# Final RMS norm reworked: output tail split between the Scalar and Vector engines, with new bank order and semaphores

A Trainium2 kernel in raw Bass, reviewed for correctness before it was run.

## The reference

~~~python
import math
import jax, jax.numpy as jnp
from jax import lax
import numpy as np
D_MODEL = 1024
BATCH = 1
SEQ = 256
DEPTH = 1
BLOCK = 128
A_GROUPS = 4
A_GROUP_DIM = 128
A_WIDTH = A_GROUPS * A_GROUP_DIM
B_HEADS = 4
B_QK_DIM = 64
B_V_DIM = 2 * B_QK_DIM
B_QK_WIDTH = B_HEADS * 2 * B_QK_DIM
B_WIDTH = B_HEADS * B_V_DIM
C_HEADS = 8
C_HEAD_DIM = 64
C_WIDTH = C_HEADS * C_HEAD_DIM
N_BRANCHES = 3
GATE_WIDTH = N_BRANCHES * D_MODEL
IN_SPLITS = (A_WIDTH, A_WIDTH, B_QK_WIDTH, B_QK_WIDTH, B_WIDTH, C_WIDTH, C_WIDTH, C_WIDTH, GATE_WIDTH)
IN_WIDTH = 2 * A_WIDTH + 2 * B_QK_WIDTH + B_WIDTH + 3 * C_WIDTH + GATE_WIDTH
N_EXPERTS = 16
N_GROUPS = 4
EXPERTS_PER_GROUP = N_EXPERTS // N_GROUPS
TOP_K = 2
D_FF_EXPERT = 512
EPS = 1e-6
kernel_name = "hybrid_gated_gmlp_diffattn_stickbreak_groupmoe"
def rms_norm(x, g):
    xf = x.astype(jnp.float32)
    y = xf * lax.rsqrt(jnp.mean(xf * xf, axis=-1, keepdims=True) + EPS)
    return (y * g.astype(jnp.float32)).astype(x.dtype)
def alibi_slopes(n):
    start = 2.0 ** (-8.0 / n)
    return jnp.asarray([start ** (i + 1) for i in range(n)], dtype=jnp.float32)
def chunked_spatial_gating(u, v, w_s, b_s, g_v):
    bsz, seq, _ = u.shape
    u = jax.nn.gelu(u)
    v = rms_norm(jax.nn.gelu(v), g_v)
    vc = v.reshape(bsz, seq // BLOCK, BLOCK, A_GROUPS, A_GROUP_DIM)
    causal = jnp.tril(jnp.ones((BLOCK, BLOCK), dtype=bool))
    w = jnp.where(causal[None], w_s, 0).astype(v.dtype)
    mixed = jnp.einsum('gts,bcsgd->bctgd', w, vc) + b_s.T.astype(v.dtype)[None, None, :, :, None]
    return u * mixed.reshape(bsz, seq, A_WIDTH)
def diff_attention(q, k, v, lam, slopes):
    bsz, seq = q.shape[:2]
    nb = seq // BLOCK
    scale = B_QK_DIM ** -0.5
    qb = jnp.moveaxis(q.reshape(bsz, nb, BLOCK, B_HEADS, 2, B_QK_DIM), 1, 0)
    key_pos = jnp.arange(seq)
    def one_block(args):
        qblk, i = args
        q_pos = i * BLOCK + jnp.arange(BLOCK)
        dist = (q_pos[:, None] - key_pos[None, :]).astype(jnp.float32)
        s = jnp.einsum('bqhmd,bkhmd->bhmqk', qblk, k).astype(jnp.float32) * scale
        s = s - slopes[None, :, None, None, None] * dist
        s = jnp.where(dist >= 0, s, -jnp.inf)
        p = jax.nn.softmax(s, axis=-1)
        a = p[:, :, 0] - lam * p[:, :, 1]
        return jnp.einsum('bhqk,bkhe->bqhe', a.astype(v.dtype), v)
    out = lax.map(one_block, (qb, jnp.arange(nb)))
    return jnp.moveaxis(out, 0, 1).reshape(bsz, seq, B_HEADS, B_V_DIM)
def stick_breaking_attention(q, k, v):
    bsz, seq = q.shape[:2]
    nb = seq // BLOCK
    scale = C_HEAD_DIM ** -0.5
    qb = jnp.moveaxis(q.reshape(bsz, nb, BLOCK, C_HEADS, C_HEAD_DIM), 1, 0)
    key_pos = jnp.arange(seq)
    def one_block(args):
        qblk, i = args
        q_pos = i * BLOCK + jnp.arange(BLOCK)
        strict = q_pos[:, None] > key_pos[None, :]
        z = jnp.einsum('bqhd,bkhd->bhqk', qblk, k).astype(jnp.float32) * scale
        log_beta = jax.nn.log_sigmoid(z)
        log_keep = jnp.where(strict, log_beta - z, 0.0)
        after = lax.cumsum(log_keep, axis=3, reverse=True) - log_keep
        a = jnp.where(strict, jnp.exp(log_beta + after), 0.0)
        return jnp.einsum('bhqk,bkhd->bqhd', a.astype(v.dtype), v)
    out = lax.map(one_block, (qb, jnp.arange(nb)))
    return jnp.moveaxis(out, 0, 1).reshape(bsz, seq, C_WIDTH)
def hybrid_mixer(xn, w_in, w_s, b_s, g_v, diff_lambda, subln_g, w_up_a, w_up_b, w_up_c, w_out, lambda_init):
    bsz, seq, _ = xn.shape
    proj = xn @ w_in
    points, acc = [], 0
    for width in IN_SPLITS[:-1]:
        acc += width
        points.append(acc)
    ua, va, qb, kb, vb, qc, kc, vc, gl = jnp.split(proj, points, axis=-1)
    y_a = chunked_spatial_gating(ua, va, w_s, b_s, g_v)
    lamp = diff_lambda.astype(jnp.float32)
    lam = jnp.exp(jnp.sum(lamp[0] * lamp[1])) - jnp.exp(jnp.sum(lamp[2] * lamp[3])) + lambda_init
    o_b = diff_attention(qb.reshape(bsz, seq, B_HEADS, 2, B_QK_DIM),
                         kb.reshape(bsz, seq, B_HEADS, 2, B_QK_DIM),
                         vb.reshape(bsz, seq, B_HEADS, B_V_DIM),
                         lam, alibi_slopes(B_HEADS))
    y_b = (rms_norm(o_b, subln_g) * (1.0 - lambda_init)).reshape(bsz, seq, B_WIDTH)
    y_c = stick_breaking_attention(qc.reshape(bsz, seq, C_HEADS, C_HEAD_DIM),
                                   kc.reshape(bsz, seq, C_HEADS, C_HEAD_DIM),
                                   vc.reshape(bsz, seq, C_HEADS, C_HEAD_DIM))
    g = jax.nn.sigmoid(gl.reshape(bsz, seq, N_BRANCHES, D_MODEL))
    merged = g[:, :, 0] * (y_a @ w_up_a) + g[:, :, 1] * (y_b @ w_up_b) + g[:, :, 2] * (y_c @ w_up_c)
    return merged @ w_out
def grouped_moe(xn, router_w, router_bias, w1, w3, w2):
    bsz, seq, d = xn.shape
    xt = xn.reshape(-1, d)
    aff = jax.nn.sigmoid((xt @ router_w).astype(jnp.float32))
    sel = aff + router_bias.astype(jnp.float32)
    grouped = sel.reshape(-1, N_GROUPS, EXPERTS_PER_GROUP)
    group_score = lax.top_k(grouped, TOP_K)[0].sum(-1)
    best = jnp.argmax(group_score, axis=-1)
    cand = jnp.take_along_axis(grouped, best[:, None, None], axis=1)[:, 0]
    _, local = lax.top_k(cand, TOP_K)
    idx = best[:, None] * EXPERTS_PER_GROUP + local
    w = jnp.take_along_axis(aff, idx, axis=1)
    w = w / jnp.sum(w, axis=-1, keepdims=True)
    gate = jnp.sum(jax.nn.one_hot(idx, N_EXPERTS, dtype=jnp.float32) * w[..., None], axis=1)
    h = jax.nn.silu(jnp.einsum('td,edf->tef', xt, w1)) * jnp.einsum('td,edf->tef', xt, w3)
    h = h * gate[:, :, None].astype(h.dtype)
    y = jnp.einsum('tef,efd->td', h, w2)
    return y.reshape(bsz, seq, d)
def setup_inputs(seed: int = 0) -> dict:
    key = jax.random.key(seed)
    ks = jax.random.split(key, 20)
    f32 = jnp.float32
    resid = (2 * DEPTH) ** -0.5
    nrm = lambda k, shape, s: jax.random.normal(k, shape, dtype=f32) * s
    return {
        "x": nrm(ks[0], (BATCH, SEQ, D_MODEL), 1.0),
        "norm_mix_gain": 1.0 + nrm(ks[1], (DEPTH, D_MODEL), 0.02),
        "w_in": nrm(ks[2], (DEPTH, D_MODEL, IN_WIDTH), D_MODEL ** -0.5),
        "gmlp_w_s": nrm(ks[3], (DEPTH, A_GROUPS, BLOCK, BLOCK), BLOCK ** -0.5),
        "gmlp_b_s": 1.0 + nrm(ks[4], (DEPTH, A_GROUPS, BLOCK), 0.02),
        "gmlp_v_gain": 1.0 + nrm(ks[5], (DEPTH, A_WIDTH), 0.02),
        "diff_lambda": nrm(ks[6], (DEPTH, 4, B_QK_DIM), 0.1),
        "diff_subln_gain": 1.0 + nrm(ks[7], (DEPTH, B_V_DIM), 0.02),
        "w_up_a": nrm(ks[8], (DEPTH, A_WIDTH, D_MODEL), A_WIDTH ** -0.5),
        "w_up_b": nrm(ks[9], (DEPTH, B_WIDTH, D_MODEL), B_WIDTH ** -0.5),
        "w_up_c": nrm(ks[10], (DEPTH, C_WIDTH, D_MODEL), C_WIDTH ** -0.5),
        "w_out": nrm(ks[11], (DEPTH, D_MODEL, D_MODEL), D_MODEL ** -0.5 * resid),
        "norm_ffn_gain": 1.0 + nrm(ks[12], (DEPTH, D_MODEL), 0.02),
        "router_w": nrm(ks[13], (D_MODEL, N_EXPERTS), D_MODEL ** -0.5),
        "router_bias": nrm(ks[14], (N_EXPERTS,), 0.01),
        "moe_w1": nrm(ks[15], (DEPTH, N_EXPERTS, D_MODEL, D_FF_EXPERT), D_MODEL ** -0.5),
        "moe_w3": nrm(ks[16], (DEPTH, N_EXPERTS, D_MODEL, D_FF_EXPERT), D_MODEL ** -0.5),
        "moe_w2": nrm(ks[17], (DEPTH, N_EXPERTS, D_FF_EXPERT, D_MODEL), D_FF_EXPERT ** -0.5 * resid),
        "final_gain": 1.0 + nrm(ks[18], (D_MODEL,), 0.02),
    }
def reference(x, norm_mix_gain, w_in, gmlp_w_s, gmlp_b_s, gmlp_v_gain, diff_lambda, diff_subln_gain,
              w_up_a, w_up_b, w_up_c, w_out, norm_ffn_gain, router_w, router_bias,
              moe_w1, moe_w3, moe_w2, final_gain):
    for l in range(DEPTH):
        lambda_init = 0.8 - 0.6 * math.exp(-0.3 * l)
        h = x + hybrid_mixer(rms_norm(x, norm_mix_gain[l]), w_in[l], gmlp_w_s[l], gmlp_b_s[l], gmlp_v_gain[l],
                             diff_lambda[l], diff_subln_gain[l], w_up_a[l], w_up_b[l], w_up_c[l], w_out[l],
                             lambda_init)
        x = h + grouped_moe(rms_norm(h, norm_ffn_gain[l]), router_w, router_bias,
                            moe_w1[l], moe_w3[l], moe_w2[l])
    return rms_norm(x, final_gain)
_drawn_inputs = setup_inputs
def setup_inputs(seed=0):
    import zlib
    import numpy as np
    out = dict(_drawn_inputs(seed))
    spreads = {}
    factors = {'norm_mix_gain': 2.781,
     'gmlp_b_s': 19.294,
     'gmlp_v_gain': 27.903,
     'final_gain': 24.51,
     'diff_lambda': 5.671,
     'diff_subln_gain': 64.0,
     'norm_ffn_gain': 8.0,
     'router_bias': 4.012}
    for name, (base, spread) in spreads.items():
        noise = np.random.default_rng([zlib.crc32(name.encode()), seed]).standard_normal(out[name].shape)
        drawn = base * np.exp(spread * noise) if base else spread * noise
        out[name] = __import__('jax').numpy.asarray(drawn.astype(out[name].dtype))
    for name, factor in factors.items():
        out[name] = (out[name] * factor).astype(out[name].dtype)
    return out
~~~

## The kernel before

This version passed the check below.

Parts that the change does not touch are left out, as marked.

~~~python
from contextlib import ExitStack
import concourse.bass as bass
import concourse.mybir as mybir
F32 = mybir.dt.float32
F32R = mybir.dt.float32r
I32 = mybir.dt.int32
ALU = mybir.AluOpType
ACT = mybir.ActivationFunctionType
AX = mybir.AxisListType
P = 128
EPS = 1e-6
LAMBDA_INIT = 0.8 - 0.6
MASKED = -1e30
def trunk(nc, x, norm_mix_gain, w_in, gmlp_w_s, gmlp_b_s, gmlp_v_gain, diff_lambda, diff_subln_gain,
          w_up_a, w_up_b, w_up_c, w_out, norm_ffn_gain, router_w, router_bias,
          moe_w1, moe_w3, moe_w2, final_gain, out):
    T, D = x.shape[1], x.shape[2]
    TT, KD = T // P, D // P
    NG = gmlp_w_s.shape[1]
    AW = NG * P
    BH, BQ = 4, 64
    CH, CD = 8, 64
    E = router_w.shape[1]
    EG = 4
    NGR = E // EG
    F = moe_w1.shape[3]
    KF = F // P
    PAIRS = E // 2
    J = 64
    STRIP = P // 4
    ROWS = 2 * P
    STRIPS = ((0, 0, 1, 1), (0, 0, 0, 1))
    FIRST, LEFT = 4, E - 4
    MAIN = 1 + LEFT // 4
    ROUNDS = 16
    W3 = 3 * P
    B_SCALE, C_SCALE = BQ ** -0.5, CD ** -0.5
    SLOPES = [(2.0 ** (-8.0 / BH)) ** (i + 1) for i in range(BH)]
    RING, MIX_RING, HI_RING = 8, 4, 4
    W1_SLOTS, W2_SLOTS, W3_SLOTS = ((7, 6), (2, 4)), (5, 1), ((0, 3), (8, 9))
    CW = 512
    UA, VA, QB, KB, VB, QC, KC, VC = range(8)
    PROJ = [QB, KB, VB, QC, KC, VC, VA, UA]
    BRANCHES = [("B", 10, w_up_b), ("C", 12, w_up_c), ("A", 8, w_up_a)]
    w_in_v = w_in[0].rearrange("(k p) n -> p k n", p=P)
    w_out_v = w_out[0].rearrange("(k p) n -> p k n", p=P)
    BY_ROWS = (VA, VB, VC)
# ... lines 48 to 52 left out
    NC = len(chunks)
    HALF = CW // 2
    NQ = 2 * len(PROJ)
    SETS = 2 * len(BRANCHES)
    OUT0 = NQ + 3 * SETS
    NU = OUT0 + 4
# ... lines 59 to 74 left out
    TIMELINE = [("proj", (0, 0)), ("proj", (0, 1)), ("proj", (1, 0)), ("proj", (1, 1)), ("ws_turn", 0),
# ... lines 76 to 101 left out
    with ExitStack() as ctx:
        def sb(name, shape, dt=F32):
            return ctx.enter_context(nc.sbuf_tensor(name, shape, dt))
        def sem(name):
            return ctx.enter_context(nc.semaphore(name))
        base = (nc.sbuf_base + 31) // 32 * 32
        ring_slab = sb("ring_slab", [P, RING * 4096 + 8192 + 4 * D + 2 * AW + 2 * 4096])
        SLOT = 4096 * 4
# ... lines 110 to 120 left out
        WORK = RING * SLOT
# ... lines 122 to 132 left out
        LATE = V + 8 * AW
# ... lines 134 to 195 left out
        YA, XA, XB, YB, ROUNDS_ROW = range(5)
# ... lines 197 to 199 left out
        bank = ctx.enter_context(nc.psum_tensor("bank", [P, 8, 512], F32))
        PJ, UP, SC, TR, OV = 0, 2, 4, 6, 7
# ... lines 202 to 205 left out
        ld_x = [sem(f"ld_x{a}") for a in range(TT)]
        ld_gain, ld_small, ld_ws, ld_final, first_half = (
            sem(n) for n in ("ld_gain", "ld_small", "ld_ws", "ld_final", "first_half"))
        consts_pool, consts_dve = sem("consts_pool"), sem("consts_dve")
        ident_ready, rw_scaled = sem("ident_ready"), sem("rw_scaled")
        pool_step = sem("pool_step")
        ws_masked = sem("ws_masked")
        bias_scaled, bias_masked = sem("bias_scaled"), sem("bias_masked")
        act_stat, dve_stat = sem("act_stat"), sem("dve_stat")
        head_mean, head_rs, head_diag = sem("head_mean"), sem("head_rs"), sem("head_diag")
        gain_turned, gain_ready = sem("gain_turned"), sem("gain_ready")
        turned = sem("turned")
        turn_taken_a, turn_taken_d = sem("turn_taken_a"), sem("turn_taken_d")
        ws_turned, wsT_ready = sem("ws_turned"), sem("wsT_ready")
        w_hi_first, w_hi_ready, w_lo_ready = sem("w_hi_first"), sem("w_hi_ready"), sem("w_lo_ready")
        y_hi_done = {name: sem("y_hi_done_" + name) for name in "BCA"}
        y_lo_done = {name: sem("y_lo_done_" + name) for name in "BCA"}
        proj_done = sem("proj_done")
        pj_taken = [sem("pj_taken0"), sem("pj_taken1")]
        b_scored, b_max, b_exp, b_comb, b_diff, b_turned, b_turn_taken = (
            sem(n) for n in ("b_scored", "b_max", "b_exp", "b_comb", "b_diff", "b_turned", "b_turn_taken"))
        b_ov, b_ov_a, b_ov_d, b_normed, b_nturned = (
            sem(n) for n in ("b_ov", "b_ov_a", "b_ov_d", "b_normed", "b_nturned"))
        c_scored, c_z, c_sp, c_summed, c_lo, c_prob, c_ov = (
            sem(n) for n in ("c_scored", "c_z", "c_sp", "c_summed", "c_lo", "c_prob", "c_ov"))
        c_abs = sem("c_abs")
        a_gelu, a_vn, a_mixed, a_biased, a_ready = (
            sem(n) for n in ("a_gelu", "a_vn", "a_mixed", "a_biased", "a_ready"))
        gate_ready, up_done, up_taken, merged = (sem(n) for n in ("gate_ready", "up_done", "up_taken", "merged"))
        merged_turned, merged_hi_ready, merged_lo_ready = (
            sem(n) for n in ("merged_turned", "merged_hi_ready", "merged_lo_ready"))
        out_done, h_ready, rows_ready = sem("out_done"), sem("h_ready"), sem("rows_ready")
        turned2, turn2_a, turn2_d = (sem(n) for n in ("turned2", "turn2_a", "turn2_d"))
        h_hi_done, h_lo_done = sem("h_hi_done"), sem("h_lo_done")
        nrs_ready, left_done, right_done = sem("nrs_ready"), sem("left_done"), sem("right_done")
        routed, aff_exp, masked, chosen_ready, pos_done, planned = (
            sem(n) for n in ("routed", "aff_exp", "masked", "chosen_ready", "pos_done", "planned"))
        stored = sem("stored")
        rs_diag_ready, rs_rows_done, rs_rows_ready = (sem(n) for n in ("rs_diag", "rs_rows", "rs_rows_ready"))
        sel_ready, gated_ready, counts_taken, filled, xg_a, xg_d = (
            sem(n) for n in ("sel", "gated", "counts_taken", "filled", "xg_a", "xg_d"))
        w1_half, w1_done, w3_half, w3_done, w2_half = (
            sem(n) for n in ("w1_half", "w1_done", "w3_half", "w3_done", "w2_half"))
        cols_done, cols_ready, selT_ready, silu_ready, he_ready, he_turned, heT_ready = (
            sem(n) for n in ("cols_done", "cols", "selT", "silu", "he", "he_turned", "heT"))
        slot_diag_ready, w_diag_ready, slot_rows_done, w_rows_done, slot_rows_ready, w_rows_ready = (
            sem(n) for n in ("slot_diag", "w_diag", "slot_rows_done", "w_rows_done", "slot_rows", "w_rows"))
        y_done, ye_a, ye_d = (sem(n) for n in ("y_done", "ye_a", "ye_d"))
        sel_step, rows_step = sem("sel_step"), sem("rows_step")
        def full_at(i):
            return slot_full[i % MIX_RING], 16 * (i // MIX_RING + 1)
        def unit_at(q):
            return (first_half, 16) if q == 0 else full_at(unit_chunk(q)[0])
        def unit_read(q):
            if q < NQ:
                return proj_done, q + 1
            if q < OUT0:
                s, r = (q - NQ) // 3, (q - NQ) % 3
                return (up_done, 2 * s + 2) if r == 2 else (proj_done, NQ + 2 * s + r + 1)
            return out_done, TT * (q - OUT0 + 1)
        def hi_at(q):
            return (w_hi_first, 1) if q == 0 else (w_hi_ready, q)
        def part_of(tensor, q):
            c, how, h = unit_chunk(q)
            chunk = tensor[:, c % MIX_RING, :].rearrange("p (k n) -> p k n", k=4 if how == "up" else KD)
            if how == "rows":
                return chunk[:, h * 4:(h + 1) * 4, :]
            n = chunk.shape[2] // 2
            return chunk[:, :, h * n:(h + 1) * n]
        def raw(q):
            return part_of(ring, q)
        def lo(q):
            return part_of(ring_lo, q)
        def hi(q):
            return w_hi[q % HI_RING][:, :].rearrange("p (k n) -> p k n", k=raw(q).shape[1])
        SS, MS, RS, NRS = 0, 8, 16, 20
        LAMP, LAME, NLAM = 24, 26, 28
        NMAX, SUM, COEF = 32, 40, 48
        SSB, MSB, RSB = 56, 64, 72
        SSV, MSV, RSV = 80, 82, 84
        COLS, SLOTS, SLOT0, GATES = 100, 104, 108, 110
        MIX_GAIN, LAST_SS = 116, 124
        def col(c, n=1):
            return st[:, c:c + n]
        def set_banks(s):
            return (PJ, UP) if s % 2 == 0 else (SC, TR)
        def out_bank(n):
            return UP if n == 0 else SC
        def turn_bank(a):
            return TR if a == 0 else PJ
        mix_scratch = diffT[:, :, :].rearrange("p m n -> p (m n)")[:, 0:AW]
        sub_gain_scaled = st[:, 90:91]
        def proj_dst(c, half):
            dst = {UA: uT, VA: va, QB: qbT, KB: kbT, VB: vb, QC: qcT, KC: kcT, VC: vc}[PROJ[c]]
            return dst[:, half, :] if PROJ[c] in BY_ROWS else dst[:, 2 * half:2 * half + 2, :]
        def bank_view(c, half):
            b = bank[:, PJ + half, :]
            return b if PROJ[c] in BY_ROWS else b.rearrange("p (h t) -> p h t", t=T)
        def slot_at(j):
            return ring[:, j, :] if j < RING else late_slots[j - RING][:, :]
        def last_round(eng):
            eng.wait_ge(planned, 1)
            return eng.value_load(plan[0:1, ROUNDS_ROW, 1:2], min_val=MAIN - 1, max_val=ROUNDS - 2)
        def fills(m, y, i):
            return 4 * m + 2 * y + i + 5
        def block_order(tensor, n, a):
            q = CW // KD
            return tensor[:, a, :].rearrange("p (k q) -> p q k", k=KD)[:, n * q:(n + 1) * q, :]
        def row_order(n, a):
            return h_sb[:, a, n * CW:(n + 1) * CW].rearrange("p (q k) -> p q k", k=KD)
        def z_banks(y):
            return (7, 6) if y else (6, 7)
        block = ctx.enter_context(nc.Block())
        @block.sync
        def _(sp):
# ... lines 321 to 344 left out
            for i in range(NC):
# ... lines 346 to 361 left out
                if i == 0:
                    sp.dma_start(dst[:, :, 0:HALF], chunks[i][:, :, 0:HALF]).then_inc(first_half, 16)
                    sp.dma_start(dst[:, :, HALF:CW], chunks[i][:, :, HALF:CW]).then_inc(slot_full[0], 16)
                else:
                    sp.dma_start(dst, chunks[i]).then_inc(slot_full[i % MIX_RING], 16)
# ... lines 367 to 407 left out
            pass_w1(2, 1, next_y)
            for b, read in enumerate((w3_half, w3_done)):
                sp.wait_ge(read, 2)
                side_w3(b, 1, 0, next_y)
            pass_w2(2, next_x)
            for b in range(2):
                side_w3(b, 1, 1, next_y)
            last = sp.value_load(plan[0:1, ROUNDS_ROW, 1:2], min_val=MAIN - 1, max_val=ROUNDS - 2)
            with sp.Fori(1, last) as m:
                next_x = experts((XA, XB), m + 1)
                pass_w1(2 * m + 1, 0, next_x)
                this_y, next_y = experts((YA, YB), m), experts((YA, YB), m + 1)
                pass_w2(2 * m + 1, this_y)
                for b in range(2):
                    load_pair(b, W3_SLOTS[0], moe_w3, next_x, w3_in[0])
                pass_w1(2 * m + 2, 1, next_y)
                pass_w2(2 * m + 2, next_x)
                for b in range(2):
                    load_pair(b, W3_SLOTS[1], moe_w3, next_y, w3_in[1])
            this_y = experts((YA, YB), last)
            sp.wait_ge(w1_done, 2 * last + 1)
            sp.dma_start(gain, final_gain.partition_broadcast(P)).then_inc(ld_final, 16)
            pass_w2(2 * last + 1, this_y)
            for a in range(TT):
                for b in range(2):
                    half = slice(b * CW, (b + 1) * CW)
                    sp.wait_ge(rows_ready, 2 * a + b + 1)
                    sp.dma_start(out[0, a * P:(a + 1) * P, half], xn[:, a, half]).then_inc(stored, 16)
            sp.wait_ge(stored, 16 * 2 * TT)
        @block.gpsimd
        def _(pool):
            pool.memset(ident[:, :], 0.0).then_inc(pool_step, 1)
            pool.wait_ge(pool_step, 1)
            pool.affine_select(out=ident[:, :], in_=ident[:, :], compare_op=ALU.not_equal, fill=1.0, base=0,
                               pattern=[[-1, P]], channel_multiplier=1).then_inc(ident_ready, 1)
            pool.memset(ones[:, :], 1.0).then_inc(pool_step, 1)
            pool.memset(c_mask[:, :], 0.0).then_inc(pool_step, 1)
            pool.iota(dist_i[:, 0:P], pattern=[[-1, P]], base=0, channel_multiplier=1).then_inc(pool_step, 1)
            pool.iota(dist_i[:, P:W3], pattern=[[-1, 2 * P]], base=P, channel_multiplier=1).then_inc(pool_step, 1)
            pool.iota(iota_i[:, :], pattern=[[1, T + J]], base=0, channel_multiplier=0).then_inc(pool_step, 1)
            pool.wait_ge(pool_step, 6)
            pool.affine_select(out=from_here[:, :], in_=ones[:, :], compare_op=ALU.is_ge, fill=0.0, base=0,
                               pattern=[[-1, P]], channel_multiplier=1).then_inc(consts_pool, 1)
            pool.affine_select(out=before[:, :], in_=ones[:, :], compare_op=ALU.is_gt, fill=0.0, base=0,
                               pattern=[[1, P]], channel_multiplier=-1).then_inc(consts_pool, 1)
            for c in (0, 2):
                pool.affine_select(out=c_mask[:, c * P:(c + 1) * P], in_=c_mask[:, c * P:(c + 1) * P],
                                   compare_op=ALU.is_gt, fill=MASKED, base=0, pattern=[[1, P]],
                                   channel_multiplier=-1).then_inc(consts_pool, 1)
            pool.wait_ge(bias_scaled, BH)
            pool.affine_select(out=b_bias[:, :, 0:P], in_=b_bias[:, :, 0:P], compare_op=ALU.is_ge, fill=MASKED,
# ... lines 459 to 470 left out
        def _(act):
            def square_sum(src, dst, width):
                act.activation(scratch_of(width), src, ACT.Square, accum_out=dst).then_inc(act_stat, 1)
            def scratch_of(width):
                return scratch[:, 0:width]
            def sqrt(dst, src, need):
                act.wait_ge(dve_stat, need)
                act.activation(dst, src, ACT.Sqrt).then_inc(act_stat, 1)
            act.preload_act_table_set("sqrt_and_others")
            act.wait_ge(ld_x[0], 16)
            square_sum(h_sb[:, 0, :], col(SS), D)
            act.wait_ge(head_mean, 2)
            act.activation(col(RS), col(MS), ACT.Sqrt).then_inc(head_rs, 1)
            act.wait_ge(ld_x[1], 16)
            act.wait_ge(act_stat, 1)
            square_sum(h_sb[:, 1, :], col(SS + 1), D)
            sqrt(col(RS + 1), col(MS + 1), 2)
            act.wait_ge(gain_ready, 1)
            for k in range(KD):
                act.wait_ge(turned, k // 2 * 2 + 2)
                act.activation(x_hi[:, k, :], bank[:, SC + k // 2, k % 2 * T:(k % 2 + 1) * T], ACT.Copy,
                               scale=col(MIX_GAIN + k)).then_inc(turn_taken_a, 1)
            def split_hi(q):
                if q >= NU:
                    return
                act.wait_ge(*unit_at(q))
                if q >= HI_RING:
                    act.wait_ge(*unit_read(q - HI_RING))
                act.activation(hi(q), raw(q), ACT.Copy).then_inc(w_hi_ready, 1)
            for q in (1, 2):
                split_hi(q)
# ... lines 502 to 504 left out
            def proj(c, half):
# ... lines 506 to 509 left out
                act.wait_ge(proj_done, 2 * c + 1)
                act.activation(proj_dst(c, 0), bank_view(c, 0), ACT.Copy).then_inc(pj_taken[0], 1)
            def b_scores(h):
                q = h % 2
                act.wait_ge(b_max, h + 1)
                for m in range(2):
                    for blk, (lo, hi) in enumerate(((0, P), (P, W3))):
                        act.activation(prob[:, 2 * q + m, lo:hi], prob[:, 2 * q + m, lo:hi], ACT.Exp,
                                       bias=col(NMAX + 4 * q + 2 * blk + m),
                                       accum_out=col(SUM + 4 * q + 2 * blk + m)).then_inc(b_exp, 1)
                if h == 0:
                    act.wait_ge(dve_stat, 4)
                    act.activation(col(LAME, 2), col(LAMP, 2), ACT.Exp).then_inc(act_stat, 1)
            def b_turn(h):
                act.wait_ge(b_turned, h + 1)
                if h >= 2:
                    act.wait_ge(b_ov, h - 1)
                act.activation(diffT[:, h % 2, :], bank[:, TR, 0:W3], ACT.Copy).then_inc(b_turn_taken, 1)
            def b_values(h):
                act.wait_ge(b_ov_d, h + 1)
                for a in range(TT):
                    if h or a:
                        act.wait_ge(b_ov_a, TT * h + a)
                    act.activation(gate[:, 0, 0:P], o_b[:, a, h, :], ACT.Square,
                                   accum_out=col(SSB + BH * a + h)).then_inc(b_ov_a, 1)
            def b_norm(_):
                act.preload_act_table_set("sqrt_and_others")
                sqrt(col(RSB, TT * BH), col(MSB, TT * BH), 6)
                act.preload_act_table_set("natural_log_exp_and_others")
            def b_done(_):
                act.wait_ge(consts_dve, 5)
                for i, b in enumerate((TR, PJ)):
                    act.wait_ge(b_nturned, i + 1)
                    act.activation(y_hi["B"][:, 2 * i:2 * i + 2, :], bank[:, b, :].rearrange("p (h t) -> p h t", t=T),
                                   ACT.Copy, scale=sub_gain_scaled).then_inc(y_hi_done["B"], 1)
            def c_keep(h):
                act.wait_ge(c_z, h + 1)
# ... lines 547 to 550 left out
                act.wait_ge(c_abs, 3 * h + 1)
                act.activation(w, w, ACT.Exp, scale=-1.0).then_inc(c_abs, 1)
                act.wait_ge(c_abs, 3 * h + 2)
                act.activation(w, w, ACT.Ln, bias=1.0).then_inc(c_abs, 1)
# ... lines 555 to 557 left out
            def c_values(h):
                if h % 2:
# ... lines 560 to 563 left out
                    act.activation(y_hi["C"][:, t, :], bank[:, OV, (t % 2) * T:(t % 2 + 1) * T],
                                   ACT.Copy).then_inc(y_hi_done["C"], 1)
            def a_gelu_(_):
                for half in range(2):
# ... lines 568 to 573 left out
                for a in range(TT):
                    if a:
                        act.wait_ge(act_stat, 6)
                    act.activation(mix_scratch, va[:, a, :], ACT.Square,
                                   accum_out=col(SSV + a)).then_inc(act_stat, 1)
                act.preload_act_table_set("sqrt_and_others")
            def a_norm(_):
# ... lines 581 to 592 left out
            def ups(s):
                split_hi(set_unit(s, 2) + 3)
                if s == 2:
                    act.wait_ge(a_ready, TT)
                    act.activation(y_hi["A"][:, :, :], uT[:, :, :], ACT.Copy).then_inc(y_hi_done["A"], 1)
            def high_rows(n, a):
                act.wait_ge(h_ready, TT * n + a + 1)
                act.activation(block_order(h_hi, n, a), row_order(n, a), ACT.Copy).then_inc(h_hi_done, 1)
            def outs(j):
                split_hi(OUT0 + j + 3)
# ... lines 603 to 611 left out
            STEPS = {"proj": lambda i: proj(*i), "splits": splits, "b_scores": b_scores, "b_turn": b_turn,
# ... lines 613 to 618 left out
            def turned_rows(a):
                act.wait_ge(turned2, 2 * a + 1)
                act.activation(hT[:, 0:4, a * P:(a + 1) * P], bank[:, turn_bank(a), :].rearrange("p (k t) -> p k t", t=P),
                               ACT.Copy).then_inc(turn2_a, 1)
            act.preload_act_table_set("sqrt_and_others")
            for a in range(TT):
                act.wait_ge(h_ready, 3 + a)
                act.wait_ge(act_stat, 8 + a)
                act.activation(junk, h_sb[:, a, :], ACT.Square, accum_out=col(SS + a)).then_inc(act_stat, 1)
                if a == 0:
                    high_rows(1, 0)
# ... lines 630 to 635 left out
            for a in range(TT):
                act.activation(rt[:, 0, a * E:(a + 1) * E], bank[:, SC, a * E:(a + 1) * E], ACT.Exp,
                               scale=col(NRS + a)).then_inc(aff_exp, 1)
            act.wait_ge(rs_rows_done, 1)
            act.activation(col_rows[:, 1, :].rearrange("p (c t) -> p c t", c=2),
                           bank[:, 6, 0:T].unsqueeze(1).to_broadcast([P, 2, T]), ACT.Copy).then_inc(rs_rows_ready, 1)
            act.preload_act_table_set("silu_and_others")
            def gathered_rows(b, k, count):
# ... lines 644 to 648 left out
            def high_y(count, b, z):
                act.wait_ge(y_done, count)
                act.activation(ye_hi[:, b, :], bank[:, z, :], ACT.Copy).then_inc(ye_a, 1)
            def expert_pass(m, y, first=False, end=False):
                n = 2 * m + y
# ... lines 654 to 656 left out
                else:
                    act.wait_ge(cols_done, 1)
                    act.activation(col(COLS, 4), bank[:, 4, 0:4], ACT.Copy).then_inc(cols_ready, 2)
                act.wait_ge(w1_done, n + 1)
                act.wait_ge(cols_ready, n + 1)
                act.activation(silu, bank[:, z1, :], ACT.Silu, scale=col(COLS + 2 * y + 1)).then_inc(silu_ready, 1)
                if y and not end:
                    act.wait_ge(w3_half, 2 * m + 2)
                    gathered_rows(5, 2, fills(m, 0, 1))
                elif first:
                    act.wait_ge(slot_rows_done, 1)
                    act.activation(slot_rows, bank[:, 4, :], ACT.Copy).then_inc(slot_rows_ready, 1)
                act.wait_ge(he_turned, n + 1)
                act.activation(heT[:, :, :], bank[:, z1, :].rearrange("p (f j) -> p f j", j=P),
                               ACT.Copy).then_inc(heT_ready, 1)
                if y and not end:
                    gathered_rows(5, 6, fills(m, 1, 1))
                high_y(4 * m + 2 * y + 1, 0, z3)
            act.wait_ge(ld_small, 16 * 8)
            for i, b in enumerate((6, 7, 4, 5)):
                gathered_rows(b, 2 * i, i + 1)
            for y in range(2):
                expert_pass(0, y, True)
            last = last_round(act)
            with act.Fori(1, last) as m:
                for y in range(2):
                    expert_pass(m, y)
            for y in range(2):
                expert_pass(last, y, end=True)
            high_y(4 * last + 4, 1, z_banks(1)[0])
            act.preload_act_table_set("sqrt_and_others")
            for b, sums_done in enumerate((left_done, right_done)):
                act.wait_ge(sums_done, 1)
                for a in range(TT):
                    if b or a:
                        act.wait_ge(act_stat, 11 + TT * b + a)
                    act.activation(gate[:, 0, :], bank[:, 2 * b + a, :], ACT.Square,
                                   accum_out=col(LAST_SS + TT * b + a)).then_inc(act_stat, 1)
            for a in range(TT):
                sqrt(col(RS + a), col(MS + a), 13 + 3 * a)
        @block.vector
        def _(dve):
            n_stat = [0]
            def stat(ins):
                n_stat[0] += 1
                ins.then_inc(dve_stat, 1)
                dve.wait_ge(dve_stat, n_stat[0])
            def mean_inverse(dst, src, width):
                stat(dve.tensor_scalar(dst, src, 1.0 / width, EPS, ALU.mult, ALU.add))
                stat(dve.reciprocal(dst, dst))
            def split_lo(q):
                if q >= NU:
                    return
                dve.wait_ge(*hi_at(q))
                dve.tensor_tensor(lo(q), raw(q), hi(q).bitcast(F32), ALU.subtract).then_inc(w_lo_ready, 1)
            dve.wait_ge(pool_step, 6)
            dve.tensor_copy(dist, dist_i).then_inc(consts_dve, 1)
            dve.tensor_copy(iota[:, :], iota_i[:, :]).then_inc(consts_dve, 1)
            dve.wait_ge(consts_dve, 2)
            for h in range(BH):
                dve.tensor_scalar(b_bias[:, h, :], dist, -SLOPES[h], None, ALU.mult).then_inc(bias_scaled, 1)
            dve.wait_ge(act_stat, 1)
            dve.tensor_scalar(col(MS), col(SS), 1.0 / D, EPS, ALU.mult, ALU.add).then_inc(head_mean, 1)
            dve.wait_ge(head_mean, 1)
            dve.reciprocal(col(MS), col(MS)).then_inc(head_mean, 1)
            dve.wait_ge(ident_ready, 1)
            dve.wait_ge(head_rs, 1)
            dve.tensor_scalar(rs_diags[:, 0, :], ident[:, :], col(RS), None, ALU.mult).then_inc(head_diag, 1)
            dve.wait_ge(gain_turned, 1)
            dve.tensor_copy(col(MIX_GAIN, KD), bank[:, UP, 0:KD]).then_inc(gain_ready, 1)
            dve.wait_ge(act_stat, 2)
            mean_inverse(col(MS + 1), col(SS + 1), D)
            dve.wait_ge(act_stat, 3)
            dve.tensor_scalar(rs_diags[:, 1, :], ident[:, :], col(RS + 1), None, ALU.mult).then_inc(head_diag, 1)
            dve.wait_ge(*unit_at(0))
            dve.tensor_copy(hi(0), raw(0)).then_inc(w_hi_first, 1)
# ... lines 733 to 792 left out
            def b_combine(h):
                q = h % 2
                if h == 0:
# ... lines 796 to 799 left out
                    stat(dve.tensor_reduce(col(LAMP, 2), gated_up[:, 0, 0:2 * BQ].rearrange("p (a q) -> p a q", q=BQ),
                                           AX.X, ALU.add))
                    dve.wait_ge(act_stat, 4)
                    dve.scalar_tensor_tensor(out=col(NLAM), in0=col(LAME + 1), scalar=-LAMBDA_INIT, in1=col(LAME),
                                             op0=ALU.add, op1=ALU.subtract).then_inc(consts_dve, 1)
# ... lines 805 to 810 left out
                lam_cols = st[:, COEF + 4 * q + 1:COEF + 4 * q + 4:2]
                dve.tensor_scalar(lam_cols, lam_cols, col(NLAM), None, ALU.mult).then_inc(b_comb, 1)
                dve.wait_ge(b_comb, 7 * h + 6)
                if h >= 2:
# ... lines 815 to 829 left out
            def b_norm(_):
                dve.wait_ge(b_ov_a, TT * BH)
                mean_inverse(col(MSB, TT * BH), col(SSB, TT * BH), P)
                dve.wait_ge(act_stat, 5)
                dve.wait_ge(b_ov_d, BH)
                o8 = o_b[:, :, :, :].rearrange("p a h n -> p (a h) n")
# ... lines 836 to 867 left out
            def a_norm(_):
                dve.wait_ge(act_stat, 7)
                mean_inverse(col(MSV, TT), col(SSV, TT), AW)
                dve.wait_ge(act_stat, 8)
                for a in range(TT):
                    dve.scalar_tensor_tensor(out=va[:, a, :], in0=va[:, a, :], scalar=col(RSV + a),
# ... lines 874 to 918 left out
            def outs(j):
                split_lo(OUT0 + j + 2)
                n, h = out_part(j)
                if h:
                    for a in range(TT):
                        dve.wait_ge(out_done, 2 * j + a + 1)
                        cols = slice(n * CW, (n + 1) * CW)
                        dve.tensor_tensor(h_sb[:, a, cols], h_sb[:, a, cols], bank[:, out_bank(n) + a, :],
                                          ALU.add).then_inc(h_ready, 1)
                if (n, h) == (0, 1):
                    for a in range(TT):
                        low_rows(0, a)
            STEPS = {"proj": lambda i: proj(*i), "splits": splits, "va_out": va_out, "ws_turn": ws_turn,
# ... lines 932 to 942 left out
            turned_rows(0)
            dve.wait_ge(act_stat, 10)
            mean_inverse(col(MS, TT), col(SS, TT), D)
            turned_rows(1)
            dve.wait_ge(act_stat, 11)
            dve.tensor_scalar(col(NRS, TT), col(RS, TT), -1.0, None, ALU.mult).then_inc(nrs_ready, 1)
            dve.tensor_tensor(rs_diag, ident[:, :].unsqueeze(1).to_broadcast([P, TT, P]),
                              col(RS, TT).unsqueeze(2).to_broadcast([P, TT, P]), ALU.mult).then_inc(rs_diag_ready, 1)
            for a in range(TT):
                low_rows(1, a)
# ... lines 953 to 969 left out
            NGT = TT * NGR
# ... lines 971 to 1098 left out
            def next_rows(m):
                dve.wait_ge(filled, 4 * m + 4)
                dve.tensor_scalar(col(SLOTS, 4), col(SLOTS, 4), float(-ROWS), None, ALU.add).then_inc(sel_step, 1)
                dve.wait_ge(sel_step, 3 * m + 1)
                for a in range(TT):
# ... lines 1104 to 1110 left out
            def pass_rows(steps, y, columns):
                dve.wait_ge(rows_step, steps)
                dve.tensor_scalar(same, slot_rows, col(SLOT0), None, ALU.is_equal).then_inc(rows_step, 1)
                dve.wait_ge(rows_step, steps + 1)
                dve.tensor_tensor(selT[:, y, :], same[:, 0:T], same[:, T:2 * T], ALU.add).then_inc(selT_ready, 1)
# ... lines 1116 to 1153 left out
                        gathered_rows(4, fills(m, 1, 0))
                    pass_rows(6 * m + 6, 0, True)
                    low_y(4 * m + 3, 0, z3)
                elif first:
                    dve.wait_ge(w_rows_done, 1)
                    dve.tensor_copy(col_rows[:, 0, :], bank[:, 5, :]).then_inc(w_rows_ready, 1)
                    next_rows(0)
                    dve.wait_ge(slot_rows_ready, 1)
                    dve.wait_ge(rs_rows_ready, 1)
                    pass_rows(0, 0, False)
                    low_y(1, 0, z3)
                    pass_rows(3, 1, False)
                else:
                    pass_rows(6 * m + 3, 1, True)
                    low_y(4 * m + 1, 0, z3)
            for y in range(2):
                expert_pass(0, y, True)
            last = last_round(dve)
            with dve.Fori(1, last) as m:
                for y in range(2):
                    expert_pass(m, y)
            for y in range(2):
                expert_pass(last, y, end=True)
            low_y(4 * last + 4, 1, z_banks(1)[0])
            for a in range(TT):
                dve.wait_ge(act_stat, 14 + a)
                stat(dve.tensor_tensor(col(MS + a), col(LAST_SS + a), col(LAST_SS + TT + a), ALU.add))
                mean_inverse(col(MS + a), col(MS + a), D)
            dve.wait_ge(ld_final, 16)
            for a in range(TT):
                dve.wait_ge(act_stat, 16 + a)
                for b in range(2):
                    half = slice(b * CW, (b + 1) * CW)
                    dve.scalar_tensor_tensor(out=xn[:, a, half], in0=bank[:, 2 * b + a, :], scalar=col(RS + a),
                                             in1=gain[:, half], op0=ALU.mult, op1=ALU.mult).then_inc(rows_ready, 1)
        @block.tensor
        def _(pe):
            pe.wait_ge(pool_step, 2)
            pe.wait_ge(ident_ready, 1)
            for i in range(5):
                pe.matmul(bank[:, UP + 1, 0:T], ident[:, :], ones[:, :].unsqueeze(1).to_broadcast([P, 2, P]),
                          start=True, stop=True)
            pe.wait_ge(ld_gain, 16)
            pe.transpose(bank[:, UP, 0:KD], gain_rows, ident[0:KD, 0:KD]).then_inc(gain_turned, 1)
            for a in range(TT):
                pe.wait_ge(head_diag, a + 1)
                for k in range(KD):
                    ins = pe.matmul(bank[:, SC + k // 2, (k % 2) * T + a * P:(k % 2) * T + (a + 1) * P],
                                    h_sb[:, a, k * P:(k + 1) * P], rs_diags[:, a, :], start=True, stop=True)
                    if a:
                        ins.then_inc(turned, 1)
            def ws_turn(_):
                pe.wait_ge(ws_masked, 1)
                pe.wait_ge(turn_taken_d, KD)
                for g in range(NG):
                    ins = pe.transpose(bank[:, TR, g * P:(g + 1) * P], ws[:, g, :], ident[:, :])
                ins.then_inc(ws_turned, 1)
            def standing_w(dst, q):
                parts = ((hi(q), x_hi), (hi(q), x_lo), (lo(q), x_hi))
                for part, (w, xp) in enumerate(parts):
                    if part == 2:
                        pe.wait_ge(w_lo_ready, q + 1)
# ... lines 1216 to 1222 left out
                return ins
            def standing_rows(b, q, s_hi, s_lo, k0, first, last, done=None):
                for a in range(TT):
                    rows = slice(a * P, (a + 1) * P)
# ... lines 1227 to 1389 left out
            STEPS = {"proj": lambda i: proj(*i), "ws_turn": ws_turn, "b_scores": b_scores, "b_turn": b_turn,
# ... lines 1391 to 1396 left out
            def turn_rows(a):
                pe.wait_ge(h_ready, 3 + a)
                for b in range(2):
                    for i in range(4):
# ... lines 1401 to 1447 left out
            def matrices(slots, k):
                return [slot_at(j).rearrange("p (k n) -> p k n", k=k) for j in slots]
            def scatter(count, y, b, done=None):
                for ready, part in ((ye_a, ye_hi), (ye_d, ye_lo)):
                    pe.wait_ge(ready, count)
# ... lines 1453 to 1548 left out
_INS = ["x", "norm_mix_gain", "w_in", "gmlp_w_s", "gmlp_b_s", "gmlp_v_gain", "diff_lambda", "diff_subln_gain",
        "w_up_a", "w_up_b", "w_up_c", "w_out", "norm_ffn_gain", "router_w", "router_bias",
        "moe_w1", "moe_w3", "moe_w2", "final_gain"]
def kernel(**inputs):
# ... lines 1553 to 1557 left out
    for name in _INS:
        a = np.ascontiguousarray(inputs[name])
        arrays["in_" + name] = a
        args.append(nc.dram_tensor("in_" + name, a.shape, mybir.dt.from_np(a.dtype), kind="ExternalInput").ap())
    args.append(nc.dram_tensor("out_0", inputs["x"].shape, F32, kind="ExternalOutput").ap())
# ... lines 1563 to 1566 left out
~~~

## The change

The end of the kernel squares the four finished PSUM banks, derives a row scale for each token tile and writes the normalised rows. The change overlaps these steps. While the Scalar engine squares one bank, the Vector engine multiplies another by `final_gain` into `xn`, following the pairing in `LAST_BANKS`. The row scale is then applied in place, tile 0 on the Vector engine and tile 1 on the Scalar engine. Each tile has its own `rows_ready` semaphore, and each store, in the sync engine's order, waits for its own half.

~~~diff
--- before.py
+++ after.py
@@ -233,9 +233,10 @@
             sem(n) for n in ("a_gelu", "a_vn", "a_mixed", "a_biased", "a_ready"))
         gate_ready, up_done, up_taken, merged = (sem(n) for n in ("gate_ready", "up_done", "up_taken", "merged"))
         merged_turned, merged_hi_ready, merged_lo_ready = (
             sem(n) for n in ("merged_turned", "merged_hi_ready", "merged_lo_ready"))
-        out_done, h_ready, rows_ready = sem("out_done"), sem("h_ready"), sem("rows_ready")
+        out_done, h_ready, weighed_banks = sem("out_done"), sem("h_ready"), sem("weighed_banks")
+        rows_ready = [sem(f"rows_ready{a}") for a in range(TT)]
         turned2, turn2_a, turn2_d = (sem(n) for n in ("turned2", "turn2_a", "turn2_d"))
         h_hi_done, h_lo_done = sem("h_hi_done"), sem("h_lo_done")
         nrs_ready, left_done, right_done = sem("nrs_ready"), sem("left_done"), sem("right_done")
         routed, aff_exp, masked, chosen_ready, pos_done, planned = (
@@ -284,8 +285,9 @@
         SSB, MSB, RSB = 56, 64, 72
         SSV, MSV, RSV = 80, 82, 84
         COLS, SLOTS, SLOT0, GATES = 100, 104, 108, 110
         MIX_GAIN, LAST_SS = 116, 124
+        LAST_BANKS = ((0, 0), (0, 1), (1, 1), (1, 0))
         def col(c, n=1):
             return st[:, c:c + n]
         def set_banks(s):
             return (PJ, UP) if s % 2 == 0 else (SC, TR)
@@ -430,9 +432,9 @@
             pass_w2(2 * last + 1, this_y)
             for a in range(TT):
                 for b in range(2):
                     half = slice(b * CW, (b + 1) * CW)
-                    sp.wait_ge(rows_ready, 2 * a + b + 1)
+                    sp.wait_ge(rows_ready[a], b + 1)
                     sp.dma_start(out[0, a * P:(a + 1) * P, half], xn[:, a, half]).then_inc(stored, 16)
             sp.wait_ge(stored, 16 * 2 * TT)
         @block.gpsimd
         def _(pool):
@@ -682,19 +684,25 @@
                 for y in range(2):
                     expert_pass(m, y)
             for y in range(2):
                 expert_pass(last, y, end=True)
+            act.preload_act_table_set("sqrt_and_others")
             high_y(4 * last + 4, 1, z_banks(1)[0])
-            act.preload_act_table_set("sqrt_and_others")
-            for b, sums_done in enumerate((left_done, right_done)):
-                act.wait_ge(sums_done, 1)
-                for a in range(TT):
-                    if b or a:
-                        act.wait_ge(act_stat, 11 + TT * b + a)
-                    act.activation(gate[:, 0, :], bank[:, 2 * b + a, :], ACT.Square,
-                                   accum_out=col(LAST_SS + TT * b + a)).then_inc(act_stat, 1)
+            for i, (b, a) in enumerate(LAST_BANKS):
+                act.wait_ge(left_done if b == 0 else right_done, 1)
+                if i:
+                    act.wait_ge(act_stat, 10 + i)
+                if i % 2:
+                    act.wait_ge(weighed_banks, i)
+                act.activation(gate[:, 0, :], bank[:, 2 * b + a, :], ACT.Square,
+                               accum_out=col(LAST_SS + TT * b + a)).then_inc(act_stat, 1)
             for a in range(TT):
                 sqrt(col(RS + a), col(MS + a), 13 + 3 * a)
+            act.wait_ge(act_stat, 16)
+            act.wait_ge(weighed_banks, 4)
+            for b in range(2):
+                half = slice(b * CW, (b + 1) * CW)
+                act.activation(xn[:, 1, half], xn[:, 1, half], ACT.Copy, scale=col(RS + 1)).then_inc(rows_ready[1], 1)
         @block.vector
         def _(dve):
             n_stat = [0]
             def stat(ins):
@@ -1174,19 +1182,25 @@
                     expert_pass(m, y)
             for y in range(2):
                 expert_pass(last, y, end=True)
             low_y(4 * last + 4, 1, z_banks(1)[0])
+            dve.wait_ge(ld_final, 16)
+            for i, (b, a) in enumerate((LAST_BANKS[j] for j in (1, 0, 3, 2))):
+                dve.wait_ge(left_done if b == 0 else right_done, 1)
+                if i % 2:
+                    dve.wait_ge(act_stat, 10 + i)
+                half = slice(b * CW, (b + 1) * CW)
+                dve.tensor_tensor(xn[:, a, half], bank[:, 2 * b + a, :], gain[:, half], ALU.mult)\
+                   .then_inc(weighed_banks, 1)
             for a in range(TT):
-                dve.wait_ge(act_stat, 14 + a)
+                dve.wait_ge(act_stat, 13 + a)
                 stat(dve.tensor_tensor(col(MS + a), col(LAST_SS + a), col(LAST_SS + TT + a), ALU.add))
                 mean_inverse(col(MS + a), col(MS + a), D)
-            dve.wait_ge(ld_final, 16)
-            for a in range(TT):
-                dve.wait_ge(act_stat, 16 + a)
-                for b in range(2):
-                    half = slice(b * CW, (b + 1) * CW)
-                    dve.scalar_tensor_tensor(out=xn[:, a, half], in0=bank[:, 2 * b + a, :], scalar=col(RS + a),
-                                             in1=gain[:, half], op0=ALU.mult, op1=ALU.mult).then_inc(rows_ready, 1)
+            dve.wait_ge(act_stat, 15)
+            dve.wait_ge(weighed_banks, 4)
+            for b in range(2):
+                half = slice(b * CW, (b + 1) * CW)
+                dve.tensor_scalar(xn[:, 0, half], xn[:, 0, half], col(RS), None, ALU.mult).then_inc(rows_ready[0], 1)
         @block.tensor
         def _(pe):
             pe.wait_ge(pool_step, 2)
             pe.wait_ge(ident_ready, 1)
~~~

## The check

The check is the build for the chip, then a run in the instruction-level simulator with its race detector on. The run must end, and the outputs must be finite and agree with the reference within bounds. The ways it can end:

A. it passes
B. a data race: two accesses to the same memory (SBUF, PSUM or DRAM) that nothing orders, a PSUM bank conflict among them
C. a semaphore race: a wait that different increments can meet, or an increment or clear that is not ordered with a wait and can change what the wait sees
D. deadlock or hang: instructions wait on each other for ever, whether the build finds the cycle, the simulator stops, or the run times out
E. NaN or inf turns up in an output or on the way
F. wrong values: finite, but they differ from the reference by more than the check allows
G. a read of memory that was never written or still holds another tile's data, or an access out of bounds
H. the build refuses the kernel: no space, an operand or instruction that the hardware rules do not allow, or a check of the builder such as low-precision accumulation
I. the chip stops the program with an error

## The review, before the run

The riskiest part is the arithmetic on `act_stat`, so its value on entry to the tail comes first.

**Entry value.**
- The head gives 1, 2 and 3: two square sums and the sqrt of `RS + 1`.
- The `LAME` exp gives 4, and the `b_norm` sqrt gives 5.
- The two `SSV` squares give 6 and 7, and the `a_norm` sqrt gives 8.
- The two `junk` squares behind `act.wait_ge(act_stat, 8 + a)` give 9 and 10.
- The next sqrt gives 11, which the Vector engine needs at `dve.wait_ge(act_stat, 11)` before `NRS`.

The visible expert passes add nothing, so the tail starts at 11. The old waits agree with this: 12 to 14 between squares, `14 + a` for the sums, `16 + a` for the roots. The new squares therefore leave `act_stat` at 12, 13, 14 and 15, and the roots leave it at 16 and 17.

**Squares on the Scalar engine.** `act.wait_ge(act_stat, 10 + i)` asks for 11, 12 and 13, where the preceding square reaches 12, 13 and 14. Each wait is one short. All four squares write the scratch `gate[:, 0, :]`. At `i = 1` the wait is already met on entry, and `weighed_banks >= 1` says nothing about square 0. Two writes to one buffer are left unordered. The kernel guards same-engine reuse with completion semaphores throughout, and the removed wait did so here.

**PSUM banks shared by the two engines.** The Vector order is (0,1), (0,0), (1,0), (1,1).
- The Scalar engine's waits on `weighed_banks` at `i = 1` and `i = 3` do cover the banks the Vector engine took first.
- In the other direction, the Vector engine at `i = 1` reads bank 0 after `act_stat >= 11`. Square 0 of that bank finishes at 12.
- At `i = 3` it reads bank 3 after 13, while that square finishes at 14.

Two engines may therefore read one bank at once. The Trainium skill's PSUM page counts read against read in the same bank and quadrant as a collision.

**Sums.** `dve.wait_ge(act_stat, 13 + a)` with `a = 0` reads `col(LAST_SS)` and `col(LAST_SS + 2)`. The latter is written by square (1,0), now fourth in `LAST_BANKS`, which finishes at 15. A wait of 13 covers only two squares. This is a plain cross-engine read that can run ahead of its write, even if the entry value were 10. For `a = 1`, 14 is sufficient.

**Row scales.** `dve.wait_ge(act_stat, 15)` precedes a read of `col(RS)`, whose sqrt finishes at 16. `act.wait_ge(act_stat, 16)` precedes use of `col(RS + 1)` as a scale, whose sqrt finishes at 17. Both are one short.

**Checked and found safe.**
- `dve_stat`: ten earlier increments, then three per tile, matching `13 + 3 * a`.
- `weighed_banks` is incremented only by the Vector engine and reaches 4; both scaling loops wait for 4.
- `rows_ready[a]` has one producing engine per tile and two increments, matching `b + 1` in sync. Splitting the semaphore avoids mixed producers.
- No cycle: Vector `i = 0` needs only `left_done` and `ld_final`; Scalar `i = 1` needs that one; Vector `i = 2` needs `right_done`; Scalar `i = 3` needs that one.
- `tensor_tensor` has one PSUM input and matching [128, 512] shapes. Copy with a per-partition scale is already used elsewhere.
- Moving the table preload before `high_y` is harmless, because Copy is in every set.
- Multiplying by gain before the row scale changes only rounding.

**Less certain.** `xn` is now first written after `left_done` and `ld_final`, without `right_done`. Any aliasing with data the right half still uses is not visible here.

**Timing.** The Vector pass over a 512-wide PSUM bank takes somewhat longer than the Scalar square. The simulated order may often produce correct values, so wrong numbers or NaN are less likely than a report of unordered accesses.

The least trusted place is the set of `act_stat` thresholds in the tail, above all `13 + a`.

A 3%, B 89%, C 2%, D 1%, E 1%, F 2%, G 1%, H 1%, I 0%.

Forecast: B.

## The result

The version failed with a data race.

~~~text
PsumBankConflict: PSUM bank conflict (core 0): DVE READ(bank) and the earlier Activation READ(bank) both use PSUM bank 0, partitions 0-31, and nothing orders them: the earlier instruction is Activation instruction #213 and engine DVE is only synchronized with Activation instructions through #212. Two engines may not access one 2048-byte PSUM bank within the same 32-partition quadrant at the same time, reads included and whether or not their bytes overlap (here partitions 0-127 on Activation and 0-127 on DVE): the bank is one single-ported RAM per partition and the hardware does not arbitrate. On trn2 the NEFF runs to completion and NRT reports TRAINIUM_NC_ERROR_TYPE_PSUM_COLLISION (NRT_EXEC_COMPLETED_WITH_ERR, code 1004), a colliding read can return corrupted data and a colliding Activation or DVE write is mostly dropped; measured for every pairing of a PE write, an Activation read or write and a DVE read or write in one block, clean across quadrants and across banks. Order the two with a semaphore wait, or put them on different banks. (neuron-cc's scheduler fences such pairs, in a pass concourse does not run; Tile serializes the accesses to each PSUM bank.)
Prior Instruction I-1080 : ACT Activation wait:S[left_done]>=1 out=[dt.float32@gate_set:[[1024, 128], [1, 512]], dt.float32@st_set+124:[[128, 128], [1, 1]]] in=[dt.float32@bank_set:[[4096, 128], [1, 512]], 0, 1, 0] func=ActivationFunctionType.Square  update:S[act_stat]++1
Current Instruction I-1898 : DVE TensorTensor wait:S[act_stat]>=11 out=[dt.float32@xn_69_set:[[2048, 128], [1, 512]]] in=[dt.float32@bank_set:[[4096, 128], [1, 512]], dt.float32@ring_49_set+28672:[[32768, 128], [1, 512]]] op=AluOpType.mult  update:S[weighed_banks]++1
~~~

## The repair

A later version passed the same check. Against the failing version:

~~~diff
--- before.py
+++ after.py
@@ -280,19 +280,19 @@
         def hi(q):
             return w_hi[q % HI_RING][:, :].rearrange("p (k n) -> p k n", k=raw(q).shape[1])
         SS, MS, RS, NRS = 0, 8, 16, 20
         LAMP, LAME, NLAM = 24, 26, 28
         NMAX, SUM, COEF = 32, 40, 48
         SSB, MSB, RSB = 56, 64, 72
         SSV, MSV, RSV = 80, 82, 84
         COLS, SLOTS, SLOT0, GATES = 100, 104, 108, 110
         MIX_GAIN, LAST_SS = 116, 124
-        LAST_BANKS = ((0, 0), (0, 1), (1, 1), (1, 0))
+        LAST_BANKS = ((0, 0), (0, 1), (1, 0), (1, 1))
         def col(c, n=1):
             return st[:, c:c + n]
         def set_banks(s):
             return (PJ, UP) if s % 2 == 0 else (SC, TR)
         def out_bank(n):
             return UP if n == 0 else SC
         def turn_bank(a):
             return TR if a == 0 else PJ
         mix_scratch = diffT[:, :, :].rearrange("p m n -> p (m n)")[:, 0:AW]
@@ -684,26 +684,26 @@
                 for y in range(2):
                     expert_pass(m, y)
             for y in range(2):
                 expert_pass(last, y, end=True)
             act.preload_act_table_set("sqrt_and_others")
             high_y(4 * last + 4, 1, z_banks(1)[0])
             for i, (b, a) in enumerate(LAST_BANKS):
                 act.wait_ge(left_done if b == 0 else right_done, 1)
                 if i:
-                    act.wait_ge(act_stat, 10 + i)
+                    act.wait_ge(act_stat, 11 + i)
                 if i % 2:
                     act.wait_ge(weighed_banks, i)
                 act.activation(gate[:, 0, :], bank[:, 2 * b + a, :], ACT.Square,
                                accum_out=col(LAST_SS + TT * b + a)).then_inc(act_stat, 1)
             for a in range(TT):
                 sqrt(col(RS + a), col(MS + a), 13 + 3 * a)
-            act.wait_ge(act_stat, 16)
+            act.wait_ge(act_stat, 17)
             act.wait_ge(weighed_banks, 4)
             for b in range(2):
                 half = slice(b * CW, (b + 1) * CW)
                 act.activation(xn[:, 1, half], xn[:, 1, half], ACT.Copy, scale=col(RS + 1)).then_inc(rows_ready[1], 1)
         @block.vector
         def _(dve):
             n_stat = [0]
             def stat(ins):
                 n_stat[0] += 1
@@ -1181,27 +1181,27 @@
                 for y in range(2):
                     expert_pass(m, y)
             for y in range(2):
                 expert_pass(last, y, end=True)
             low_y(4 * last + 4, 1, z_banks(1)[0])
             dve.wait_ge(ld_final, 16)
             for i, (b, a) in enumerate((LAST_BANKS[j] for j in (1, 0, 3, 2))):
                 dve.wait_ge(left_done if b == 0 else right_done, 1)
                 if i % 2:
-                    dve.wait_ge(act_stat, 10 + i)
+                    dve.wait_ge(act_stat, 11 + i)
                 half = slice(b * CW, (b + 1) * CW)
                 dve.tensor_tensor(xn[:, a, half], bank[:, 2 * b + a, :], gain[:, half], ALU.mult)\
                    .then_inc(weighed_banks, 1)
             for a in range(TT):
-                dve.wait_ge(act_stat, 13 + a)
+                dve.wait_ge(act_stat, 14 + a)
                 stat(dve.tensor_tensor(col(MS + a), col(LAST_SS + a), col(LAST_SS + TT + a), ALU.add))
                 mean_inverse(col(MS + a), col(MS + a), D)
-            dve.wait_ge(act_stat, 15)
+            dve.wait_ge(act_stat, 16)
             dve.wait_ge(weighed_banks, 4)
             for b in range(2):
                 half = slice(b * CW, (b + 1) * CW)
                 dve.tensor_scalar(xn[:, 0, half], xn[:, 0, half], col(RS), None, ALU.mult).then_inc(rows_ready[0], 1)
         @block.tensor
         def _(pe):
             pe.wait_ge(pool_step, 2)
             pe.wait_ge(ident_ready, 1)
             for i in range(5):
~~~

## Which parts matter

Each of these was run through the same check:

- only the part of the repair at lines 1190 to 1190 (from `dve.wait_ge(act_stat, 10 + i)`) of the failing version: failed with a data race ("RaceCondition: Single-core race (core 0) / WRITE(gate) without proper synchronization with prior op WRITE(gate) which is Activation instruction #213, but this WRITE is only synchronized with Activation instructions through #212. / Prior Instruction I-1080 : ACT Activation wait:S[left_done]>=1 out=[dt.float32@gate_set:[[1024, 128], [1, 512]], dt.float32@st_set+124:[[128, 128], [1, 1]]] in=[dt.float32@bank_set:[[4096, 128], [1, 512]], 0, 1, 0] func=ActivationFunctionType.Square  update:S[act_stat]++1")
- the repair without its part at lines 289 to 289 (from `LAST_BANKS = ((0, 0), (0, 1), (1, 1), (1, 0))`) of the failing version: failed with a data race ("RaceCondition: Single-core race (core 0) / WRITE(st) without proper synchronization with prior op READ(st) which is DVE instruction #390, but this WRITE is only synchronized with DVE instructions through #388. / Prior Instruction I-1905 : DVE TensorTensor wait:S[act_stat]>=14 out=[dt.float32@st_set+8:[[128, 128], [1, 1]]] in=[dt.float32@st_set+124:[[128, 128], [1, 1]], dt.float32@st_set+126:[[128, 128], [1, 1]]] op=AluOpType.add  update:S[dve_stat]++1")
- the repair without its part at lines 693 to 693 (from `act.wait_ge(act_stat, 10 + i)`) of the failing version: failed with a data race ("RaceCondition: Single-core race (core 0) / WRITE(gate) without proper synchronization with prior op WRITE(gate) which is Activation instruction #213, but this WRITE is only synchronized with Activation instructions through #212. / Prior Instruction I-1080 : ACT Activation wait:S[left_done]>=1 out=[dt.float32@gate_set:[[1024, 128], [1, 512]], dt.float32@st_set+124:[[128, 128], [1, 1]]] in=[dt.float32@bank_set:[[4096, 128], [1, 512]], 0, 1, 0] func=ActivationFunctionType.Square  update:S[act_stat]++1")
- the repair without its part at lines 700 to 700 (from `act.wait_ge(act_stat, 16)`) of the failing version: failed with a data race ("RaceCondition: Single-core race (core 0) / READ(st) without proper synchronization with prior op WRITE(st) which is Activation instruction #218, but this READ is only synchronized with Activation instructions through #217. / Prior Instruction I-1095 : ACT Activation wait:S[dve_stat]>=16 out=[dt.float32@st_set+17:[[128, 128], [1, 1]]] in=[dt.float32@st_set+9:[[128, 128], [1, 1]], 0, 1, 0] func=ActivationFunctionType.Sqrt  update:S[act_stat]++1")
- the repair without its part at lines 1195 to 1198 (from `dve.wait_ge(act_stat, 13 + a)`) of the failing version: failed with a data race ("RaceCondition: Single-core race (core 0) / READ(st) without proper synchronization with prior op WRITE(st) which is Activation instruction #216, but this READ is only synchronized with Activation instructions through #215. / Prior Instruction I-1091 : ACT Activation wait:S[weighed_banks]>=3 out=[dt.float32@gate_set:[[1024, 128], [1, 512]], dt.float32@st_set+127:[[128, 128], [1, 1]]] in=[dt.float32@bank_set+1536:[[4096, 128], [1, 512]], 0, 1, 0] func=ActivationFunctionType.Square  update:S[act_stat]++1")
- only the part of the repair at lines 289 to 289 (from `LAST_BANKS = ((0, 0), (0, 1), (1, 1), (1, 0))`) of the failing version: failed with a data race, as before

## Why

**The fault.** The waits on `act_stat` in the new tail count from 10, but the semaphore already stands at 11 when the tail begins. The earlier increments are:

- 1 to 3: the head's two square sums and the sqrt of `RS + 1`.
- 4: the `LAME` exp.
- 5: the `b_norm` sqrt.
- 6 and 7: the two `SSV` squares.
- 8: the `a_norm` sqrt.
- 9 and 10: the two `junk` squares.
- 11: the sqrt that `dve.wait_ge(act_stat, 11)` awaits before `NRS`.

The four last squares therefore end at 12 to 15, and the two roots at 16 and 17.

**How the message arises.** The Scalar engine's first square reads bank 0, `LAST_BANKS[0]`, and raises `act_stat` from 11 to 12. The Vector engine takes bank 1 first, then bank 0. For bank 0 its guard `dve.wait_ge(act_stat, 10 + i)` with `i = 1` asks for 11, which holds before the square runs. The tool prints exactly this: the Vector read waits for `S[act_stat]>=11` and is only synchronized with Activation instructions through #212, while the square is #213.

**The repair, part by part.**

- Line 1190, `11 + i` on the Vector engine, orders bank 0 after its square (12) and the fourth multiply after the third square (14). Applied alone, it replaces the bank conflict with the next race. The repair without it was not run.
- Line 693, `11 + i` on the Scalar engine, orders successive squares, which all write `gate[:, 0, :]`. Without it the run fails on two writes of `gate`.
- Line 700, 17 in place of 16, covers the second root. Without it the scale `col(RS + 1)` races with #218, which writes `st` column 17.
- Lines 1195 to 1198 hold two changes that were tested together. `14 + a` makes tile 1's sum wait for the fourth square, #216. Without this part the sum's read of `st` races with #216, which writes column 127. Tile 0's sum is already covered there by the repaired wait for 14 at line 1190. Raising 15 to 16 before `col(RS)` is needed by the count, since that root ends at 16, but this line alone was not run.
- Line 289 removes a second, separate fault. In the failing order, bank `(1, 0)` is squared fourth and writes column 126, which tile 0's sum reads. Even with every threshold raised, `14 + a` at `a = 0` covers only three squares. The run without this line reports that pair: the sum reads columns 124 and 126, and a later write of `st` is ordered only through Vector instruction #388. The new order squares `(1, 0)` third, so 14 is enough. Line 289 alone still fails with a data race.

Each changed wait adds an order that the lower threshold did not give, and line 289 changes which bank is squared third. In the printed tail `gate[:, 0, :]` is only scratch, so whether line 693 would change any value on a chip is not shown. The move of `preload_act_table_set`, the split of `rows_ready`, the `weighed_banks` waits and the early wait on `ld_final` stand unchanged in the passing version, so they are not at fault.

**Not settled.** No printed run gives the numeric output of the failing version, so it is not shown whether the values would also have been wrong.

## On a chip

Yes, if the two reads overlap: the Trainium skill's PSUM page measures ScalarE-read against VectorE-read on one bank and quadrant as a collision: the run completes with status 1004 and colliding reads mostly return wrong data. Whether these two reads would really overlap in time on a chip is not shown. By the code, tile 0's sum could also read `LAST_SS + 2` before the fourth square writes it, which would give a wrong row scale without an error.

## The review in hindsight

The forecast was right, and the step that decided it was the count of `act_stat` on entry, 11. From it the review placed the reported conflict exactly: the Vector engine "reads bank 0 after `act_stat >= 11`. Square 0 of that bank finishes at 12". The runs of parts also bear out the `gate` race, the short wait before the second root and the separate fault of order in tile 0's sum.

There is one point of emphasis and one small flaw. The review named the `act_stat` thresholds of the tail, above all `13 + a`, as the least trusted place; the report comes from the Vector bank guard, which belongs to that set, stands earlier in the Vector engine's code and is one short, while 13 at `a = 0` was two short of the 15 it needed. The closing remark that "The simulated order may often produce correct values" was not worked out. In the run without the reordering, where the thresholds were even one higher, the report lists the sum's read as the access prior to the conflicting write.

## What to carry to other kernels

When waits with literal thresholds are rewritten on a semaphore that the whole kernel shares, list every earlier increment and state the value on entry; where each increment adds 1, a `wait_ge` threshold one too low is met early, so no hang points to it, and it leaves the last increment it was meant to cover unordered unless another wait or an explicit drain covers it. When the order of producers changes, work out again for each consumer which producer is the last it needs: here raising every `act_stat` threshold of the tail by one still left a race until the bank order changed too. The Scalar and Vector engines need ordering even when both only read one PSUM bank in the same quadrant, whichever of them goes first.
